# A change to a kernel

A Trainium2 kernel in raw Bass. Each change is traced through the code before it is run; then its result is given, and at the end why.

## The inputs

From the reference program:

~~~python
D_MODEL = 1024
BATCH = 1
SEQ = 1024
DEPTH = 2
DEC_BATCH = 8
DEC_SEQ = 8
PAST_LEN = 2048
PAGE_SIZE = 128
N_EVEN = (DEPTH + 1) // 2
N_ODD = DEPTH // 2
HALF_W = D_MODEL // 2
H_A = 4
DV_A = HALF_W // H_A
DK_A = DV_A // 2
RET_CHUNK = 128
RET_THETA = 10000.0
G_B = 4
DG_B = HALF_W // G_B
MLP_CHUNK = 128
H_C = 4
DK_C = 128
DV_C = HALF_W // H_C
HGRN_CHUNK = 64
HD_D = 64
HQ_D = HALF_W // HD_D
HKV_D = 2
WINDOW = 128
ROPE_THETA = 500000.0
ROT_DIM_D = HD_D // 4
N_MEM = 256
H_X = 4
HD_X = 128
D_FF = ((8 * D_MODEL // 3 + 255) // 256) * 256
CONV_W = 3
EPS = 1e-6
EVEN_SIZES = (H_A * DK_A, H_A * DK_A, H_A * DV_A, H_A * DV_A, G_B * DG_B, G_B * DG_B)
ODD_SIZES = (H_C * DK_C, H_C * DK_C, H_C * DV_C, H_C * DV_C, HQ_D * HD_D, HKV_D * HD_D, HKV_D * HD_D)
EVEN_OUT = H_A * DV_A + G_B * DG_B
ODD_OUT = H_C * DV_C + HQ_D * HD_D
kernel_name = 'hybrid_retention_gmlp_hgrn2_swa_step'
F32 = jnp.float32
~~~

The reference program's inputs, by name, type and shape:

~~~text
x_prompt: float32 [1, 1024, 1024]
x_sample: float32 [8, 8, 1024]
state_ret: float32 [1, 8, 4, 64, 128]
state_hgrn: float32 [1, 8, 4, 128, 128]
cache_swa_k: float32 [1, 8, 128, 2, 64]
cache_swa_v: float32 [1, 8, 128, 2, 64]
cache_mem_k: float32 [2, 8, 256, 4, 128]
cache_mem_v: float32 [2, 8, 256, 4, 128]
state_ffn_conv: float32 [2, 8, 2, 2816]
mem_prompt: float32 [1, 256, 1024]
norm_mix_g: float32 [2, 1024]
norm_mem_g: float32 [2, 1024]
norm_ffn_g: float32 [2, 1024]
ev_w_in: float32 [1, 1024, 2560]
ev_w_out: float32 [1, 1024, 1024]
ret_gn_g: float32 [1, 4, 128]
mlp_norm_g: float32 [1, 4, 128]
mlp_w_s: float32 [1, 4, 128, 128]
mlp_b_s: float32 [1, 4, 128]
od_w_in: float32 [1, 1024, 2816]
od_w_out: float32 [1, 1024, 1024]
hgrn_lb_logits: float32 [2, 512]
hgrn_onorm_g: float32 [1, 4, 128]
swa_qnorm_g: float32 [1, 64]
swa_knorm_g: float32 [1, 64]
swa_sinks: float32 [1, 8]
mem_w_q: float32 [2, 1024, 512]
mem_w_kv: float32 [2, 1024, 1024]
mem_qnorm_g: float32 [2, 128]
mem_knorm_g: float32 [2, 128]
mem_w_o: float32 [2, 512, 1024]
ffn_w_gate: float32 [2, 1024, 2816]
ffn_w_up: float32 [2, 1024, 2816]
ffn_conv_w: float32 [2, 3, 2816]
ffn_conv_b: float32 [2, 2816]
ffn_w_down: float32 [2, 2816, 1024]
~~~

## The kernel

This version passes the check below. Parts that the changes do not touch are left out, as marked.

~~~python
from contextlib import ExitStack
import numpy as np
import concourse.bass as bass
from concourse import mybir
F32 = mybir.dt.float32
F32R = mybir.dt.float32r
ALU = mybir.AluOpType
ACT = mybir.ActivationFunctionType
AX = mybir.AxisListType
P = 128
D = 1024
KT = D // P
SEQ, NB, NS = 1024, 8, 8
S = NB * NS
T = SEQ + S
NBLK = SEQ // P
HEADS = 4
DK_A = 64
FF = 2816
FT = FF // P
MEM = 256
WIN = 128
EPS = 1e-6
# ... lines 24 to 29 left out
    def __init__(self, sem):
        self.sem, self.base = sem, 0
    def at(self, n):
        return n + self.base
# ... lines 34 to 36 left out
    def __init__(self, sem):
        self.sem, self.n, self.term = sem, 0, None
    def now(self):
        return self.n if self.term is None else self.term + self.n
    def next(self):
        self.n += 1
        return self.now()
# ... lines 44 to 49 left out
    def __init__(self, buf=None, first=0, func=None, times=None, rows=None, residual=False, norm=None, rotate=None, into=None,
                 squares=False, heads=None, tiles=None):
        self.heads, self.tiles = heads, tiles
        self.buf, self.first, self.func, self.times, self.rows, self.residual = buf, first, func, times, rows, residual
        self.norm, self.rotate, self.into, self.squares = norm, rotate, into, squares
class Meanwhile:
    def __init__(self, vector, scalar):
        self.vector, self.scalar = vector, scalar
class Early:
    def __init__(self, loads, vector, scalar):
        self.loads, self.vector, self.scalar = loads, vector, scalar
class Lead:
    def __init__(self, srcs, gain=None, inv=None, spill=False, reload=None, arriving=None, summed=False):
        self.summed = summed
        self.srcs, self.gain, self.inv, self.spill, self.reload, self.arriving = srcs, gain, inv, spill, reload, arriving
# ... lines 65 to 69 left out
def _build(nc, io, ctx):
# ... lines 71 to 75 left out
    def count(name):
        if name not in counts:
            counts[name] = Count(sem(name))
        return counts[name]
    base = (nc.sbuf_base + 31) // 32 * 32
    slab = [0]
    def place(name, floats, dtype=F32, at=None):
# ... lines 83 to 88 left out
    X, _ = place("residual", KT * T)
    Hf, at = place("work_h", 2 * KT * T)
    HHf, _ = place("moving_hi", KT * T, F32R, at)
    HLf, _ = place("moving_lo", KT * T, F32R, at + KT * T)
    Rf, at = place("work_r", 13 * T)
    HIDH, _ = place("hidden_hi", PART * T, F32R, at)
    HIDL, _ = place("hidden_lo", PART * T, F32R, at + PART * T)
    MEMHI, _ = place("memory_hi", KT * MEM, F32R, at + 8 * T)
    MEMLO, _ = place("memory_lo", KT * MEM, F32R, at + 2048)
    Wf, at = place("work_w", 6 * D)
# ... lines 99 to 101 left out
    CST, _ = place("constants", 4 * T + 1408)
    COS, SIN, SPARE, MASK = CST[:, 0:T], CST[:, T:2 * T], tiled(CST[:, 2 * T:4 * T]), CST[:, 4 * T:4 * T + 1408]
    IDENT, ROT, ONES, ONES128, ONES64 = (place(n, P)[0] for n in ("ident", "rot", "ones1024", "ones128", "ones64"))
    GAIN, _ = place("gains", 3 * KT)
    COL, _ = place("columns", 64)
    SM, _ = place("small", 80)
    EPSC, _ = place("eps", 1)
    ONE, _ = place("one", 1)
    CENTER, _ = place("center", P)
    ctx.enter_context(nc.sbuf_tensor("slab", [P, slab[0]], F32))
    X, H, R = tiled(X), tiled(Hf), tiled(Rf)
    HH, HL, HIDH, HIDL = tiled(HHf), tiled(HLf), tiled(HIDH), tiled(HIDL)
    OT = X
    PS = ctx.enter_context(nc.psum_tensor("psum", [P, 8, 512], F32))
    OTf = X[:, :, :].rearrange("p a b -> p (a b)")
    PSf = PS[:, :, :].rearrange("p a b -> p (a b)")
    def view(flat, at, *dims):
        n = 1
        for d in dims:
            n *= d
        v = flat[:, at:at + n]
        if len(dims) == 2:
            v = v.rearrange("p (a b) -> p a b", b=dims[1])
        if len(dims) == 3:
            v = v.rearrange("p (a b c) -> p a b c", b=dims[1], c=dims[2])
        return v
    dve_own, pool_own = Chain(sem("dve_own")), Chain(sem("pool_own"))
    w_loaded = [count(f"w_loaded{s}") for s in range(2)]
    w_split = count("w_split")
    prefetched = [0]
    ahead = [False]
    tile_full, tile_free = count("tile_full"), count("tile_free")
    loaded, stored, reloaded = count("loaded"), count("stored"), count("reloaded")
    stores = [0]
    def store(eng, dst, src):
        eng.dma_start(dst, src).then_inc(stored.sem, 16)
        stores[0] += 16
# ... lines 139 to 142 left out
            def _(pool):
                for z in zero:
                    nc.gpsimd.memset(z, 0.0).then_inc(cleared.sem, 1)
            @block.sync
            def _(sp):
                if zero:
                    sp.wait_ge(cleared.sem, cleared.at(len(zero)))
                for dst, src in pairs:
                    sp.dma_start(dst, src).then_inc(loaded.sem, 16)
                sp.wait_ge(loaded.sem, loaded.at(16 * len(pairs)))
# ... lines 153 to 175 left out
    def load_weights(sp, pick, chunks, then, o=0, all_split=False):
# ... lines 177 to 180 left out
        rounds(sp, chunks, body, start=1 if prefetched[0] else 0)
# ... lines 182 to 225 left out
    squared, square_used, summed, rooted = count("squared"), count("square_used"), count("summed"), count("rooted")
    hi_made, lo_made = count("hi_made"), count("lo_made")
    arrived = [count(f"x_arrived{q}") for q in range(KT // 2)]
    SQ, ACC = [R[:, 9, :], R[:, 10, :]], R[:, 11, :]
# ... lines 230 to 246 left out
    def sum_squares(pe, bank):
        for out, (b, w) in ((PS[:, 6, :], (0, 512)), (PS[:, 7, :], (512, 512)), (PS[:, bank, 448:512], (1024, 64))):
            last = pe.matmul(out, ONES[:, :], ACC[:, b:b + w], start=True, stop=True)
        last.then_inc(summed.sem, 1)
    def onto_residual(dve, c, s, o, squares):
        dve.wait_ge(tile_full.sem, tile_full.at(c + (o + 1)))
        for ps, a, m, rows in pieces(3 * s):
# ... lines 254 to 295 left out
    def moved_in(block, pick, kt, chunks, then, lead, split_on="gpsimd", loads=(), after_split=None, first=()):
# ... lines 297 to 316 left out
        def _(pool):
            if split_on == "gpsimd":
                split_weights(nc.gpsimd, kt, chunks, skip)
            split_ahead(pool, chunks, then)
            if after_split:
                after_split(pool)
        return skip
    def products(pe, src, kt, chunks, spans, paced=None, norm=False, turn=None, o=0, summed_before=False):
# ... lines 325 to 360 left out
    def project(pick, src, kt, chunks, to, spans=SPANS, then=None, lead=None, split_on="gpsimd",
                loads=(), meanwhile=None, zero=(), early=None):
# ... lines 363 to 414 left out
                def _(dve):
                    split_weights(nc.vector, kt, chunks, skip)
# ... lines 417 to 547 left out
            def _(pe):
                for b, (srcs, dsts) in enumerate(pairs):
                    for x, v in enumerate(srcs):
                        m = v.shape[1]
                        last = pe.transpose(PS[0:m, b, x * P:(x + 1) * P], v, IDENT[:, :])
                    last.then_inc(turned.sem, 1)
            @block.scalar
            def _(act):
                for b, (srcs, dsts) in enumerate(pairs):
                    act.wait_ge(turned.sem, turned.at(b + 1))
                    m = srcs[0].shape[1]
                    ps = PS[0:m, b, 0:len(srcs) * P].rearrange("p (j n) -> p j n", n=P)
                    for dst, c in dsts:
                        act.activation(dst, ps[:, :, c], ACT.Copy)
        turned.adds(len(pairs))
    def pieces(bank, spans=SPANS):
# ... lines 564 to 566 left out
    def cut(buf, tile, a, m, rows):
        v = buf[:, bass.ds(tile, 1), a:a + m].rearrange("p a b -> p (a b)")
        return v.rearrange("p (r b) -> p r b", r=rows) if rows > 1 else v
# ... lines 570 to 574 left out
        squared, summed, rooted = count("tile_squared"), count("tile_summed"), count("tile_rooted")
        meaned, centered, scaled, turned = count("tile_meaned"), count("tile_centered"), count("tile_scaled"), count("tile_center_made")
# ... lines 577 to 639 left out
                def _(pool):
                    for t in range(n_t):
                        pool.wait_ge(scaled.sem, scaled.at(t + 1))
                        nc.gpsimd.tensor_tensor(dsts[t], srcs[t], times[t], ALU.mult)
                        if beside:
                            beside[2](pool, t)
            if loads:
                @block.sync
                def _(sp):
                    for dst, src in loads:
                        sp.dma_start(dst, src).then_inc(loaded.sem, 16)
                    sp.wait_ge(loaded.sem, loaded.at(16 * len(loads)))
                    if beside:
                        beside[3](sp)
# ... lines 654 to 664 left out
            def _(pe):
                for t, x in enumerate(tiles):
                    if t >= 2:
                        pe.wait_ge(taken.sem, taken.at(t - 1))
                    for n, (a, m) in enumerate(SPANS):
                        last = pe.matmul(PS[:, 3 * (t % 2) + n, 0:m], ROT[:, :], x[:, a:a + m], start=True, stop=True)
                    last.then_inc(rotated.sem, 1)
            @block.gpsimd
            def _(pool):
                for t, x in enumerate(tiles):
                    pool.wait_ge(rotated.sem, rotated.at(t + 1))
                    nc.gpsimd.tensor_tensor(x, x, COS[:, :], ALU.mult).then_inc(cosined.sem, 1)
# ... lines 677 to 693 left out
        def _(sp):
            for dst, src in consts:
                sp.dma_start(dst, src).then_inc(loaded.sem, 16)
            for c in range(2):
                sp.dma_start(slot(WRAW[c], KT), chunk(io["ev_w_in"][:, 512:1024], KT, c)).then_inc(w_loaded[c].sem, 16)
            prefetched[0] = 2
            sp.wait_ge(loaded.sem, loaded.at(16 * len(consts)))
# ... lines 701 to 719 left out
    env.hi_made, env.summed, env.rooted = hi_made, summed, rooted
    env.sum_squares, env.roots, env.pass_of, env.w_split = sum_squares, roots, pass_of, w_split
    env.ONES = ONES
    env.COL = COL
    env.COS = COS
    env.CST = CST
    env.EPSC = EPSC
# ... lines 727 to 734 left out
    env.Hf = Hf
    env.IDENT = IDENT
    env.MASK = MASK
    env.ONES128 = ONES128
# ... lines 739 to 742 left out
    env.PS = PS
    env.PSf = PSf
    env.R = R
    env.ROT = ROT
    env.Rf = Rf
# ... lines 748 to 756 left out
    env.count = count
    env.cut = cut
    env.dve_own = dve_own
# ... lines 760 to 766 left out
    env.store = store
    env.stored = stored
    env.stores = stores
    env.tile_norm = tile_norm
    env.view = view
# ... lines 772 to 775 left out
    env.lo_made = lo_made
# ... lines 777 to 782 left out
    env.ACC = ACC
# ... lines 784 to 792 left out
    env.tile_full = tile_full
    env.tile_free = tile_free
    def run(stage, *args, **options):
        stage(*args, **options)
# ... lines 797 to 802 left out
def _layer0(nc, io, env, run):
    g = env
    X, H, OT, R, Rf, Hf, OTf, PS, PSf, view, count, P_ = g.X, g.H, g.OT, g.R, g.Rf, g.Hf, g.OTf, g.PS, g.PSf, g.view, g.count, P
    MASK, COS, SIN, COL, SM, IDENT = g.MASK, g.COS, g.SIN, g.COL, g.SM, g.IDENT
    dve_own = g.dve_own
# ... lines 808 to 818 left out
    INV = g.SPARE[:, 1, :]
    ws = [g.columns(w_in[:, 512 * i:512 * (i + 1)], KT, 4) for i in range(5)]
    out = g.columns(io["ev_w_out"], KT, 8)
    run(g.project, ws[1][0], HHL, KT, 4, To(OT, times=INV, rows=VA), then=ws[4], lead=Lead([X[:, k, :] for k in range(KT)], gain=0, inv=INV, arriving=True), loads=tables)
    run(g.project, ws[4][0], HHL, KT, 4, To(OT, func=ACT.Gelu, times=INV, rows=VB), then=ws[0])
    centered, squared, var, rooted, rows = (count(n) for n in ("gate_centered", "gate_squared", "gate_var", "gate_rooted", "gate_rows"))
# ... lines 825 to 851 left out
        act.activation(inv, inv, ACT.Sqrt, scale=1.0 / P, bias=g.EPSC[:, 0:1]).then_inc(rooted.sem, 1)
    run(g.project, ws[0][0], HHL, KT, 4, To(R, 0, times=INV, rotate=(g.ROT, COS, SIN, OT[:, 0, :])), then=ws[2])
    run(g.project, ws[2][0], HHL, KT, 4, To(OT, 0, func=ACT.Silu, times=INV), then=ws[3], meanwhile=Meanwhile([center_rows, scale_rows, gain_rows], root_rows))
    for c in (centered, squared, var, rooted, rows):
        c.adds(1)
    run(g.project, ws[3][0], HHL, KT, 4, To(OT, 4, func=ACT.Gelu, times=INV), then=out)
# ... lines 858 to 864 left out
    def retention():
# ... lines 866 to 870 left out
        with nc.Block() as block:
            @block.tensor
            def _(pe):
# ... lines 874 to 885 left out
                for j, (a, m) in enumerate(TOK):
                    AT, KD, QD = bufs(j)
# ... lines 888 to 911 left out
            def _(dve):
                dve.memset(STATE[0], 0.0).then_inc(s_ready.sem, 1)
                def operands(j):
                    a, m = TOK[j]
                    b = 6 * (j % 2)
                    AT, KD, QD = bufs(j)
# ... lines 918 to 944 left out
            def _(act):
                for j, (a, m) in enumerate(TOK):
                    act.wait_ge(o_ready.sem, o_ready.at(j + 1))
                    act.activation(H[:, 0:4, a:a + m], PS[:, 3, :].rearrange("p (h n) -> p h n", n=P)[:, :, 0:m], ACT.Copy).then_inc(o_out.sem, 1)
# ... lines 949 to 951 left out
    def new_sample_states():
        spread, made, updated = count("spread"), count("states_made"), count("states_updated")
        VBD = view(Rf, 0, 2, NB, 256)
        KD = view(COS[:, :], 512, 2, P)
# ... lines 956 to 968 left out
            def _(pe):
                for pr in range(2):
                    pe.wait_ge(spread.sem, spread.at(pr + 1))
                    for c in range(4):
                        pe.matmul(PS[:, pr * 4 + c, :], KD[0:S, pr, :], VBD[0:S, pr, 2 * c:2 * c + 2, :].rearrange("p a b -> p (a b)"), start=True, stop=True).then_inc(made.sem, 1)
# ... lines 974 to 1003 left out
    def mix_bias(dve, t):
# ... lines 1005 to 1008 left out
        for j in steps[t]:
            a, m = TOK[j]
            dve.wait_ge(mixed.sem, mixed.at(j + 1))
            ps, tmp = PS[:, 6 + j % 2, :].rearrange("p (g t) -> p g t", t=P), mix_room(j)
# ... lines 1013 to 1026 left out
    def keep_chunk(sp):
        g.store(sp, io["chunk_v_sample"], VB[0:S, 8, :])
        sp.wait_ge(g.stored.sem, g.stored.at(g.stores[0]))
# ... lines 1030 to 1033 left out
        beside=(mix_product, mix_bias, mix_gate, keep_chunk))
    mixed.adds(9)
    mix_taken.adds(9)
# ... lines 1037 to 1043 stand in the diff
    last_turned = count("att_last_turned")
    n = len(units)
    outs, k = [], 0
    for u in units:
        k += u.last
        outs.append(k)
    def probs(u):
        return view(room, (u % 2) * 1024, 4, 256) if units[u].G > 1 else view(room, (u % 2) * 1024, 1, 256)
    def turned_probs(u):
        return view(room, 2048 + (u % 2) * 1024, 2, 4, P)
    def stat(u, k):
        return SM[:, (u % 2) * 32 + 4 * k:(u % 2) * 32 + 4 * k + 4]
# ... lines 1056 to 1058 left out
    with nc.Block() as block:
        @block.tensor
        def _(pe):
            def scores(u):
# ... lines 1063 to 1074 left out
            def outputs(u):
# ... lines 1076 to 1094 left out
        def _(dve):
            def peak(u):
# ... lines 1097 to 1100 left out
                if x.mask is not None:
                    if u >= 2:
                        dve.wait_ge(turned.sem, turned.at(u - 1))
                    p = probs(u)[0:r, :, 0:x.W]
                    dve.tensor_tensor(p, s, x.mask, ALU.add).then_inc(dve_own.sem, 1)
                    dve.wait_ge(dve_own.sem, dve_own.next())
                    s = p
# ... lines 1108 to 1114 stand in the diff
                    dve.wait_ge(dve_own.sem, dve_own.next())
                    last = dve.tensor_tensor(df, nm, x.sink, ALU.subtract)
                last.then_inc(peaked.sem, 1)
            def norm(u):
# ... lines 1119 to 1122 left out
                if x.sink is not None:
                    dve.tensor_tensor(l, l, es, ALU.add).then_inc(dve_own.sem, 1)
# ... lines 1125 to 1135 left out
        def _(act):
            def place(u):
                if units[u].last:
                    act.wait_ge(out_ready.sem, out_ready.at(u + 1))
                    units[u].place(act, 6 + units[u].bank).then_inc(out_taken.sem, 1)
            for u in range(n + 2):
                if u < n:
                    x = units[u]
                    r = x.rows
                    act.wait_ge(peaked.sem, peaked.at(u + 1))
                    if u >= 2:
# ... lines 1147 to 1153 stand in the diff
                    last.then_inc(exped.sem, 1)
                if 1 <= u <= n:
                    v = u - 1
# ... lines 1157 to 1164 left out
                if u >= 2:
                    place(u - 2)
            if turned_last:
# ... lines 1168 to 1181 stand in the diff
    def scalar(act):
        act.activation(g.view(g.MEMHI, 0, KT, MEM), MT, ACT.Copy).then_inc(halved.sem, 1)
    def vector(dve):
        dve.wait_ge(halved.sem, l + 1)
        dve.tensor_tensor(g.view(g.MEMLO, 0, KT, MEM), MT, g.view(g.MEMHI, 0, KT, MEM).bitcast(F32), ALU.subtract)
    return Early([(MT, io["memT"].rearrange("(k p) m -> p k m", p=P)),
                  (g.COL[:, 8:9], io["mem_knorm_g"][l]), (g.COL[:, 9:10], io["mem_qnorm_g"][l])], vector, scalar)
def _memory(nc, io, env, run, l):
    g = env
# ... lines 1191 to 1212 stand in the diff
        def raw(c):
            if c < 4:
                return g.slot(g.WRAW[c % 2], KT), g.chunk(w_kv, KT, c)
# ... lines 1216 to 1221 left out
        with nc.Block() as block:
            @block.sync
            def _(sp):
                def fetch(c):
                    sp.wait_ge(w_split.sem, w_split.at(c - 1))
                    dst, src = raw(c)
# ... lines 1228 to 1241 left out
            def _(pool):
                for c in range(4, 8):
                    pool.wait_ge(w_loaded[c % 2].sem, loads_done(c))
                    pool.wait_ge(full.sem, full.at(c - 1))
                    if c == 4:
                        pool.wait_ge(w_split.sem, w_split.at(4))
                    g.halve(nc.gpsimd, c % 2, KT)
                pool.wait_ge(w_loaded[0].sem, w_loaded[0].at(16 * 7))
                pool.wait_ge(full.sem, full.at(11))
                pool.wait_ge(w_split.sem, w_split.at(12))
                g.halve(nc.gpsimd, 0, 4)
            @block.tensor
            def _(pe):
# ... lines 1255 to 1260 stand in the diff
                    for k in range(KT):
                        last = g.pass_of(pe, PS[:, 3 * (c % 2), 0:MEM], (hi[:, k, :], lo[:, k, :]), (MTH[:, k, :], MTL[:, k, :]), k, KT)
                    last.then_inc(full.sem, 1)
                def query_chunk(c):
                    ready(c)
                    hi, lo = g.slot(g.WHI[c % 2], KT), g.slot(g.WLO[c % 2], KT)
                    if c == 4:
                        for k in range(KT):
                            pe.wait_ge(lo_made.sem, lo_made.at(k + 1))
# ... lines 1270 to 1275 left out
                    last.then_inc(full.sem, 1)
                def value_chunk(c):
# ... lines 1278 to 1283 stand in the diff
                        for mt in range(2):
                            a = slice(mt * P, mt * P + P)
                            last = g.pass_of(pe, PS[:, mt, :], (MTH[:, k, a], MTL[:, k, a]), (hi[:, k2, :], lo[:, k2, :]), k, KT)
# ... lines 1287 to 1302 stand in the diff
                last.then_inc(ksummed.sem, 1)
                query_chunk(5)
                pe.wait_ge(krooted.sem, krooted.at(1))
                sum_queries(0)
                query_chunk(6)
                sum_queries(1)
# ... lines 1309 to 1317 stand in the diff
                def raise_weights(c):
                    act.wait_ge(w_loaded[c % 2].sem, loads_done(c))
                    act.wait_ge(full.sem, full.at(c - 1))
                    act.activation(g.WHI[c % 2][:, 0:1024], g.WRAW[c % 2][:, 0:1024], ACT.Copy).then_inc(raised.sem, 1)
# ... lines 1322 to 1344 stand in the diff
                raise_weights(3)
                for t in range(4, KT):
                    raise_tile(t)
                act.wait_ge(free.sem, free.at(4))
                act.activation(KSQ, KEYS, ACT.Square).then_inc(ksquared.sem, 1)
# ... lines 1350 to 1367 stand in the diff
                    dve.wait_ge(raised.sem, raised.at(c if c < 4 else c - 4))
                    dve.tensor_tensor(g.WLO[c % 2][:, 0:1024], g.WRAW[c % 2][:, 0:1024], g.WHI[c % 2][:, 0:1024].bitcast(F32), ALU.subtract).then_inc(w_split.sem, 1)
                def lower_tile(t):
                    dve.wait_ge(hi_made.sem, hi_made.at(t + 1))
                    dve.scalar_tensor_tensor(g.HL[:, t, :], X[:, t, :], g.GAIN[:, KT + t:KT + t + 1], g.HH[:, t, :].bitcast(F32), ALU.mult, ALU.subtract).then_inc(lo_made.sem, 1)
                def take_keys(c):
                    dve.wait_ge(full.sem, full.at(c + 1))
                    dve.tensor_copy(KEYS[:, c * MEM:(c + 1) * MEM], PS[:, 3 * (c % 2), 0:MEM]).then_inc(free.sem, 1)
# ... lines 1376 to 1426 stand in the diff
        a = j * P
        def scores(pe, ps):
            for h in range(HEADS):
                last = pe.matmul(ps[:, h, :], Q[:, h, a:a + P], MK[:, h, :], start=True, stop=True)
            return last
        def outputs(pe, pt, bank):
            for h in range(HEADS):
                for kt in range(2):
                    last = pe.matmul(PS[:, bank, h * P:(h + 1) * P], MV[:, kt, h * P:(h + 1) * P], pt[:, kt, h, :], start=(kt == 0), stop=(kt == 1))
# ... lines 1436 to 1442 stand in the diff
        def scores(pe, ps):
            pe.wait_ge(keys_in[bt].sem, keys_in[bt].at(16))
            for h in range(HEADS):
# ... lines 1446 to 1448 left out
        def outputs(pe, pt, bank):
            pe.wait_ge(values_in[bt].sem, values_in[bt].at(16))
            for h in range(HEADS):
                for kt in range(2):
                    for b in range(4):
                        last = pe.matmul(PS[32 * b:32 * b + 32, bank, h * P:(h + 1) * P], pt[:, kt, h, 32 * b:32 * b + 32], VC[:, 2 * b + kt, h * P:(h + 1) * P],
                                         start=(kt == 0), stop=(kt == 1))
# ... lines 1456 to 1462 stand in the diff
        last.then_inc(turned.sem, 1)
    def place_samples(act, bt):
        for b in range(4):
# ... lines 1466 to 1482 stand in the diff
def _feed_forward(nc, io, env, run, l):
    g = env
    X, H, OT, R, OTf, PS, view, count, dve_own = g.X, g.H, g.OT, g.R, g.OTf, g.PS, g.view, g.count, g.dve_own
    GW = 2 + SEQ + NB * (2 + NS)
    GATE = [g.CST[:, i * GW:(i + 1) * GW] for i in range(2)]
    CONV = [g.CST[:, 2 * GW + i * T:2 * GW + (i + 1) * T] for i in range(2)]
    at = 2 * GW + 2 * T
    PAST, TAPS = (dst for dst, src in _conv_loads(g, io, l))
    KEEP = view(g.CST, at + FT * 20, FT, 18)
    INV = R[:, 12, :]
    parts, o = [], 0
    for first in range(0, FT, PART):
# ... lines 1495 to 1500 left out
        for first, tiles, o_hidden, o_down in parts:
            ws.append((_gate_and_up(g, io, l, first, tiles), KT, o_hidden))
            ws.append((g.columns(io["ffn_w_down"][l, first * P:(first + tiles) * P, :], tiles, 8), tiles, o_down))
        last = g.columns(io["od_w_in"][:, 1024:1536], KT, 4) if l == 0 else None
        return [(w, kt, o, (ws[i + 1][0] if i + 1 < len(ws) else last)) for i, (w, kt, o) in enumerate(ws)]
    def feed_forward():
        convolved, gelued, made = count("ff_convolved"), count("ff_gelued"), count("ff_made")
        full, free = g.tile_full, g.tile_free
# ... lines 1509 to 1511 left out
        with nc.Block() as block:
# ... lines 1513 to 1524 left out
            def _(pool):
                for i, ((pick, chunks), kt, o, then) in enumerate(steps()):
                    g.split_weights(nc.gpsimd, kt, chunks, skip if i == 0 else True, o)
                    g.split_ahead(pool, chunks, then, o)
            @block.tensor
            def _(pe):
                def tile_halved(k):
                    pe.wait_ge(g.lo_made.sem, g.lo_made.at(k + 1))
                for first, tiles, o_hidden, o_down in parts:
                    def tile_made(k):
                        pe.wait_ge(made.sem, made.at(first + k + 1))
                    g.products(pe, (g.HH, g.HL), KT, 2 * tiles, SPANS, None if first else tile_halved, o=o_hidden, summed_before=not first)
                    g.products(pe, (g.HIDH, g.HIDL), tiles, 8, SPANS, tile_made, o=o_down)
            @block.scalar
            def _(act):
                g.lead_scalar(act, lead)
                with act.Fori(0, FT // 2) as i:
                    for t in range(2):
                        act.wait_ge(convolved.sem, convolved.at(i * 2 + (t + 1)))
                        act.activation(CONV[t], CONV[t], ACT.Gelu).then_inc(gelued.sem, 1)
                if l == 0:
                    g.rounds(act, 8, lambda c, s, i: g.square_residual(act, c, parts[-1][3]))
            def hidden_tile(dve, i, t, first, o):
                G, C = GATE[t], CONV[t]
# ... lines 1549 to 1571 left out
                keep = KEEP[:, bass.ds(f, 1), :].rearrange("p a b -> p (a b)")
# ... lines 1573 to 1612 left out
    at = 2 * (2 + SEQ + NB * (2 + NS)) + 2 * T
# ... lines 1614 to 1617 left out
def _layer1(nc, io, env, run):
    g = env
    X, H, OT, R, Rf, Hf, OTf, PS, PSf, view, count = g.X, g.H, g.OT, g.R, g.Rf, g.Hf, g.OTf, g.PS, g.PSf, g.view, g.count
    MASK, COS, SIN, COL, SM, IDENT, SPARE = g.MASK, g.COS, g.SIN, g.COL, g.SM, g.IDENT, g.SPARE
    dve_own = g.dve_own
# ... lines 1623 to 1649 left out
            def _(act):
                act.wait_ge(peaked.sem, peaked.at(1))
                act.activation(COL[:, 16:24], COL[:, 16:24], ACT.Exp).then_inc(exped.sem, 1)
# ... lines 1653 to 1655 left out
    INV = SPARE[:, 1, :]
    ws = [g.columns(w_in[:, 512 * i:512 * (i + 1)], KT, 4) for i in range(5)]
    run(g.project, ws[2][0], HHL, KT, 4, To(OT, times=INV, rows=IC), then=ws[0], lead=Lead([X[:, k, :] for k in range(KT)], gain=0, inv=INV, spill=True, summed=True))
    run(g.project, ws[0][0], HHL, KT, 4, To(R, 0, func=ACT.Silu, times=INV), then=ws[1])
    run(g.project, ws[1][0], HHL, KT, 4, To(R, 4, func=ACT.Sigmoid, times=INV))
# ... lines 1661 to 1666 left out
    HALF = P // 2
# ... lines 1668 to 1673 left out
    def hgrn(h):
# ... lines 1675 to 1688 left out
        with nc.Block() as block:
# ... lines 1690 to 1856 left out
            def _(pe):
# ... lines 1858 to 1862 left out
                def score(lv):
# ... lines 1864 to 1866 left out
                    for j, (a, m) in enumerate(TOK if tokens(lv) == T else TOK[:-1]):
                        ps = PS[:, lv % 2, j * HALF:(j + 1) * HALF] if j < NBLK else PS[0:S, 2 + lv % 2, 0:S // 2]
# ... lines 1869 to 1892 left out
                def outputs():
# ... lines 1894 to 1945 left out
    KD, V = R[:, 8, :], R[:, 9, :]
    VD = view(Rf, T, 9, 2, P)
    KC, VC = view(Rf, T + 2304, NB, WIN), view(Rf, T + 3328, NB, 2, P)
    QZ, QC = view(Rf, T + 5376, 2, 4, P), view(Rf, T + 6400, 2, P)
    BAND, SMASK = view(MASK[:, :], 0, MEM), view(MASK[:, :], MEM, 2, 192)
# ... lines 1951 to 1967 left out
    def spread_queries():
        with nc.Block() as block:
            @block.vector
            def _(dve):
                dve.tensor_scalar(COL[:, 40:50], COL[:, 40:50], -1.0, None, ALU.mult).then_inc(dve_own.sem, 1)
                dve.wait_ge(dve_own.sem, dve_own.next())
                for bt in range(2):
                    for b in range(4):
                        a = SEQ + (bt * 4 + b) * NS
                        src = OT[:, 4:8, a:a + NS]
                        dve.tensor_copy(QC[:, bt, b * 32:(b + 1) * 32].rearrange("p (i t) -> p i t", t=NS), src)
                        dve.tensor_copy(QZ[:, bt, b, b * 32:(b + 1) * 32].rearrange("p (i t) -> p i t", t=NS), src)
    run(spread_queries)
    def prompt_unit(j, s):
        a = j * P
        first = a if j == 0 else a - P
        W = a + P - first
        r = slice(64 * s, 64 * s + 64)
        def scores(pe, ps):
# ... lines 1987 to 1989 left out
        def outputs(pe, pt, bank):
# ... lines 1991 to 1995 left out
        def place(act, bank):
            return act.activation(OT[:, 4:8, a:a + P], PS[:, bank, :].rearrange("p (i n) -> p i n", n=P), ACT.Copy)
        mask = BAND[:, MEM - W:MEM].unsqueeze(1).to_broadcast([P, 4, W])
        return Unit(P, 4, W, [(x, P) for x in range(0, W, P)], scores, outputs, place, j % 2, s == 0, s == 1, mask, SINK[:, 4 * s:4 * s + 4])
    def sample_unit(bt, s):
        r = slice(64 * s, 64 * s + 64)
        def scores(pe, ps):
# ... lines 2003 to 2005 left out
        def outputs(pe, pt, bank):
# ... lines 2007 to 2011 left out
        def place(act, bank):
            a = SEQ + bt * 32
            return act.activation(OT[:, 4:8, a:a + 32].rearrange("p i (b t) -> p i b t", t=NS),
# ... lines 2015 to 2036 stand in the diff
    half = rot // 2
    inv = (np.float32(theta) ** (-np.arange(half, dtype=np.float32) / np.float32(half))).astype(np.float32)
    pos = np.concatenate([np.arange(SEQ), np.tile(2048 + np.arange(NS), NB)]).astype(np.float32)
# ... lines 2040 to 2048 left out
def _retention_tables():
    scale = DK_A ** -0.5
# ... lines 2051 to 2175 left out
~~~

## The check

Each version is built for the chip and then run in the instruction-level simulator with its race detector on. The run must end, and the outputs must be finite and agree with the reference within bounds. A version can fail by a data race, a semaphore race, a deadlock, NaN or inf, wrong values, a read of memory that it has not written, or a refusal by the build. The simulator fills memory that was never written with NaN and refuses most reads of bytes that still belong to an earlier tile.

## Change 1, to the kernel above

~~~diff
--- before.py
+++ after.py
@@ -1037,7 +1037,7 @@
     causal.adds(2)
     run(g.project, out[0], HHL, KT, 8, To(residual=True, squares=True), then=g.columns(io["mem_w_kv"][0], KT, 8), lead=Lead([OT[:, t, :] for t in range(KT)], reload=io["xT"]),
         early=_memory_early(g, io, 0))
-def _attend(nc, g, units, scale, room, turned_last=None):
+def _attend(nc, g, units, scale, room, turned_last=None, keep=()):
     count, PS, view, Hf, SM, dve_own = g.count, g.PS, g.view, g.Hf, g.SM, g.dve_own
     scored, peaked, exped, normed, turned, pt_ready, out_ready, out_taken = (count("att_" + n) for n in (
         "scored", "peaked", "exped", "normed", "turned", "pt_ready", "out_ready", "out_taken"))
@@ -1108,7 +1108,9 @@
                 mx, nm, df = stat(u, 0)[0:r, 0:x.G], stat(u, 1)[0:r, 0:x.G], stat(u, 2)[0:r, 0:x.G]
                 dve.tensor_reduce(mx, s, AX.X, ALU.max).then_inc(dve_own.sem, 1)
                 dve.wait_ge(dve_own.sem, dve_own.next())
-                if x.sink is None:
+                if x.scales is not None:
+                    last = dve.tensor_tensor(nm, mx, x.scales[1], ALU.mult)
+                elif x.sink is None:
                     last = dve.tensor_scalar(nm, mx, -scale, None, ALU.mult)
                 else:
                     dve.scalar_tensor_tensor(nm, mx, -scale, x.sink, ALU.mult, ALU.min).then_inc(dve_own.sem, 1)
@@ -1147,7 +1149,8 @@
                         act.wait_ge(turned.sem, turned.at(u - 1))
                     for q in range(x.G):
                         src = ps_scores(u)[0:r, q, 0:x.W] if x.mask is None else probs(u)[0:r, q, 0:x.W]
-                        last = act.activation(probs(u)[0:r, q, 0:x.W], src, ACT.Exp, bias=stat(u, 1)[0:r, q:q + 1], scale=scale,
+                        last = act.activation(probs(u)[0:r, q, 0:x.W], src, ACT.Exp, bias=stat(u, 1)[0:r, q:q + 1],
+                                              scale=scale if x.scales is None else x.scales[0][:, q:q + 1],
                                               accum_out=stat(u, 4)[0:r, q:q + 1])
                     if x.sink is not None:
                         last = act.activation(stat(u, 3)[0:r, 0:x.G], stat(u, 2)[0:r, 0:x.G], ACT.Exp)
@@ -1168,14 +1171,20 @@
                 for i in range(2):
                     act.wait_ge(last_turned.sem, last_turned.at(i + 1))
                     turned_last[1](act, i)
+        if keep:
+            @block.sync
+            def _(sp):
+                for dst, src in keep:
+                    g.store(sp, dst, src)
+                sp.wait_ge(g.stored.sem, g.stored.at(g.stores[0]))
     last_turned.adds(2 if turned_last else 0)
     for c in (scored, peaked, exped, normed, turned, pt_ready, out_ready):
         c.adds(n)
     out_taken.adds(outs[-1])
 class Unit:
-    def __init__(self, rows, G, W, keys, scores, outputs, place, bank, first=True, last=True, mask=None, sink=None):
+    def __init__(self, rows, G, W, keys, scores, outputs, place, bank, first=True, last=True, mask=None, sink=None, scales=None):
         self.rows, self.G, self.W, self.keys, self.scores, self.outputs, self.place = rows, G, W, keys, scores, outputs, place
-        self.bank, self.first, self.last, self.mask, self.sink = bank, first, last, mask, sink
+        self.bank, self.first, self.last, self.mask, self.sink, self.scales = bank, first, last, mask, sink, scales
 def _memory_early(g, io, l):
     MT = g.view(g.Rf, 4096, KT, MEM)
     halved = g.count("memory_halved")
@@ -1191,22 +1200,24 @@
     X, R, Rf, Hf, PS, PSf, view, COL, CST = g.X, g.R, g.Rf, g.Hf, g.PS, g.PSf, g.view, g.COL, g.CST
     MK, MV = view(Rf, 0, HEADS, MEM), view(Rf, 1024, 2, 512)
     MTH, MTL = view(g.MEMHI, 0, KT, MEM), view(g.MEMLO, 0, KT, MEM)
-    Q, OUT, INV = R[:, 4:8, :], R[:, 9:13, :], R[:, 12, :]
-    QSQ, QROOT = CST[:, 0:T], CST[:, T:2 * T]
+    Q, OUT = R[:, 4:8, :], R[:, 9:13, :]
+    QSQ, ROWS, QSS = [CST[:, 0:SEQ], CST[:, 3200:3200 + SEQ]], CST[:, 4288:5312], view(Rf, 12 * T, HEADS, S)
+    SCALE, NEGATIVE, VAR = (view(CST, 5568 + 40 * i, NBLK + 2, HEADS) for i in range(3))
+    XS, XMEAN, SPREAD = view(CST, 5312, 2, 4, 32), CST[:, 5688:5698], view(CST, 2 * T + 768, 2, 4, 32)
     KEYS, KSQ, KROOT = CST[:, 2 * T:2 * T + 1024], CST[:, 0:1024], CST[:, T:T + 1024]
     STAGE = [CST[:, 4096 + 512 * bt:4608 + 512 * bt] for bt in range(2)]
     w_kv, w_q, w_o = io["mem_w_kv"][l], io["mem_w_q"][l], g.columns(io["mem_w_o"][l], 4, 8)
     keys_in, values_in = [g.count(f"memory_keys{bt}") for bt in range(2)], [g.count(f"memory_values{bt}") for bt in range(2)]
-    RANGES = [(0, 512), (512, 512), (1024, 64)]
     def caches(bt):
         b = slice(4 * bt, 4 * bt + 4)
         return [(view(Hf, bt * 8192, 16, MEM), io["cache_mem_kT"][l, b].rearrange("b h d m -> d (b h) m")),
                 (view(Hf, bt * 8192 + 4096, 8, 512), io["cache_mem_v"][l, b].rearrange("b (k p) n -> p (b k) n", p=P))]
     def project_memory():
         w_split, w_loaded, full, free = g.w_split, g.w_loaded, g.tile_full, g.tile_free
-        summed, rooted, hi_made, lo_made, dve_own = g.summed, g.rooted, g.hi_made, g.lo_made, g.dve_own
+        hi_made, lo_made, dve_own = g.hi_made, g.lo_made, g.dve_own
         raised, ksquared, ksummed, krooted = (g.count("mem_" + n) for n in ("w_raised", "keys_squared", "keys_summed", "keys_rooted"))
-        qsquared, qsummed, qrooted, qnormed = (g.count("mem_" + n) for n in ("q_squared", "q_summed", "q_rooted", "q_normed"))
+        qsquared, qsummed, qkept, qturned = (g.count("mem_" + n) for n in ("q_squared", "q_summed", "q_kept", "q_turned"))
+        spread, meaned, varied, rooted = (g.count("mem_" + n) for n in ("samples_spread", "x_meaned", "q_varied", "q_rooted"))
         skip = g.ahead[0]
         assert skip
         g.ahead[0] = True
@@ -1255,6 +1266,8 @@
                 def ready(c):
                     pe.wait_ge(w_split.sem, w_split.at(c + 1))
                     pe.wait_ge(free.sem, free.at(c - 1))
+                    if c >= 6:
+                        pe.wait_ge(qsquared.sem, qsquared.at(c - 5))
                 def key_chunk(c):
                     ready(c)
                     hi, lo = g.slot(g.WHI[c % 2], KT), g.slot(g.WLO[c % 2], KT)
@@ -1278,6 +1291,7 @@
                     pe.wait_ge(w_split.sem, w_split.at(c + 1))
                     if c == 8:
                         pe.wait_ge(free.sem, free.at(7))
+                        pe.wait_ge(qsquared.sem, qsquared.at(3))
                     hi, lo = (b[c % 2][:, 0:1024].rearrange("p (k n) -> p k n", n=512) for b in (g.WHI, g.WLO))
                     for k2 in range(2):
                         k = 2 * (c - 8) + k2
@@ -1287,16 +1301,29 @@
                     last.then_inc(full.sem, 1)
                 def sum_queries(t):
                     pe.wait_ge(qsquared.sem, qsquared.at(t + 1))
-                    for q, (b, w) in enumerate(RANGES):
-                        n = 3 * t + q
-                        if n >= 2:
-                            pe.wait_ge(qrooted.sem, qrooted.at(n - 1))
-                        pe.matmul(PS[:, 6 + n % 2, 0:w], g.ONES128[:, :], QSQ[:, b:b + w], start=True, stop=True).then_inc(qsummed.sem, 1)
-                g.sum_squares(pe, 5)
+                    for n in range(2):
+                        last = pe.matmul(PS[32 * t:32 * t + 32, 6 + n, :], g.ONES128[:, 0:32], QSQ[t % 2][:, n * 512:(n + 1) * 512], start=True, stop=True)
+                    last.then_inc(qsummed.sem, 1)
+                def sum_samples():
+                    for t in range(HEADS):
+                        last = pe.matmul(PS[32 * t:32 * t + 32, 2, 0:S], g.ONES128[:, 0:32], QSS[:, t, :], start=True, stop=True)
+                    last.then_inc(qsummed.sem, 1)
+                def mean_tokens():
+                    pe.wait_ge(spread.sem, spread.at(1))
+                    for j in range(NBLK + 2):
+                        block = g.ACC[:, j * P:(j + 1) * P] if j < NBLK else XS[:, j - NBLK].rearrange("p a b -> p (a b)")
+                        last = pe.matmul(PS[:, 2, S + j:S + j + 1], block, g.ONES[:, 0:1], start=True, stop=True)
+                    last.then_inc(meaned.sem, 1)
+                def turn_sums():
+                    pe.wait_ge(qkept.sem, qkept.at(1))
+                    pe.wait_ge(free.sem, free.at(8))
+                    for j in range(NBLK + 2):
+                        block = ROWS[:, j * P:(j + 1) * P] if j < NBLK else SPREAD[:, j - NBLK].rearrange("p a b -> p (a b)")
+                        last = pe.transpose(PS[:, 3 + j // 4, (j % 4) * P:(j % 4 + 1) * P], block, g.IDENT[:, :])
+                    last.then_inc(qturned.sem, 1)
                 for c in range(4):
                     key_chunk(c)
                 query_chunk(4)
-                pe.wait_ge(rooted.sem, rooted.at(1))
                 pe.wait_ge(ksquared.sem, ksquared.at(1))
                 for i in range(2):
                     last = pe.matmul(PS[:, 6 + i, :], g.ONES128[:, :], KSQ[:, i * 512:(i + 1) * 512], start=True, stop=True)
@@ -1309,9 +1336,12 @@
                 query_chunk(7)
                 sum_queries(2)
                 value_chunk(8)
+                sum_queries(3)
+                sum_samples()
+                mean_tokens()
                 value_chunk(9)
-                sum_queries(3)
                 value_chunk(10)
+                turn_sums()
                 value_chunk(11)
             @block.scalar
             def _(act):
@@ -1322,23 +1352,16 @@
                 def raise_tile(t):
                     act.activation(g.HH[:, t, :], X[:, t, :], ACT.Copy, scale=g.GAIN[:, KT + t:KT + t + 1]).then_inc(hi_made.sem, 1)
                 def square_query(t):
-                    act.wait_ge(free.sem, free.at(4 + t + 1))
-                    if t:
-                        act.wait_ge(qsummed.sem, qsummed.at(3 * t))
-                    act.activation(QSQ, R[:, 4 + t, :], ACT.Square).then_inc(qsquared.sem, 1)
-                def root_query(t):
-                    for q, (b, w) in enumerate(RANGES):
-                        n = 3 * t + q
-                        if q == 0 and t:
-                            act.wait_ge(qnormed.sem, qnormed.at(t))
-                        act.wait_ge(qsummed.sem, qsummed.at(n + 1))
-                        act.activation(QROOT[:, b:b + w], PS[:, 6 + n % 2, 0:w], ACT.Sqrt, bias=g.EPSC[:, 0:1]).then_inc(qrooted.sem, 1)
+                    act.wait_ge(full.sem, full.at(4 + t + 1))
+                    if t >= 2:
+                        act.wait_ge(qsummed.sem, qsummed.at(t - 1))
+                    b = 3 * (t % 2)
+                    act.activation(QSQ[t % 2][:, 0:768].rearrange("p (a b) -> p a b", b=384), PS[:, b:b + 2, 0:384], ACT.Square)
+                    act.activation(QSQ[t % 2][:, 768:SEQ], PS[:, b + 2, 0:256], ACT.Square)
+                    act.activation(QSS[:, t, :], PS[:, b + 2, 256:320], ACT.Square).then_inc(qsquared.sem, 1)
                 raise_weights(1)
                 raise_tile(0)
                 raise_tile(1)
-                act.wait_ge(summed.sem, summed.at(1))
-                act.activation(INV[:, 0:1024].rearrange("p (a b) -> p a b", b=512), PS[:, 6:8, :], ACT.Sqrt, bias=g.EPSC[:, 0:1])
-                act.activation(INV[:, 1024:T], PS[:, 5, 448:512], ACT.Sqrt, bias=g.EPSC[:, 0:1]).then_inc(rooted.sem, 1)
                 raise_weights(2)
                 raise_tile(2)
                 raise_tile(3)
@@ -1350,18 +1373,19 @@
                 act.wait_ge(ksummed.sem, ksummed.at(1))
                 act.activation(KROOT.rearrange("p (a b) -> p a b", b=512), PS[:, 6:8, :], ACT.Sqrt, bias=g.EPSC[:, 0:1]).then_inc(krooted.sem, 1)
                 square_query(0)
-                act.wait_ge(qnormed.sem, qnormed.at(0) + 1)
-                root_query(0)
                 square_query(1)
-                root_query(1)
                 square_query(2)
-                root_query(2)
                 raise_weights(8)
                 raise_weights(9)
                 square_query(3)
                 raise_weights(10)
-                root_query(3)
+                act.wait_ge(qsummed.sem, qsummed.at(5))
+                act.activation(ROWS.rearrange("p (a b) -> p a b", b=512), PS[:, 6:8, :], ACT.Copy)
+                act.activation(SPREAD, PS[:, 2, 0:S].rearrange("p (a b) -> p a b", b=32).unsqueeze(2).to_broadcast([P, 2, 4, 32]), ACT.Copy).then_inc(qkept.sem, 1)
                 raise_weights(11)
+                act.wait_ge(varied.sem, varied.at(1))
+                act.activation(VAR, VAR, ACT.Sqrt).then_inc(rooted.sem, 1)
+                act.activation(XMEAN[:, 0:1], g.EPSC[:, 0:1], ACT.Exp)
             @block.vector
             def _(dve):
                 def lower_weights(c):
@@ -1376,51 +1400,52 @@
                 def take_query(t):
                     dve.wait_ge(full.sem, full.at(4 + t + 1))
                     for ps, a, m, rows in g.pieces(3 * (t % 2)):
-                        last = dve.tensor_tensor(g.cut(R, 4 + t, a, m, rows), ps, INV[:, a:a + m].rearrange("p (r b) -> p r b", r=rows) if rows > 1 else INV[:, a:a + m], ALU.mult)
+                        last = dve.tensor_scalar(g.cut(R, 4 + t, a, m, rows), ps, COL[:, 9:10], None, ALU.mult)
                     last.then_inc(free.sem, 1)
-                def norm_query(t):
-                    dve.wait_ge(qrooted.sem, qrooted.at(3 * t + 3))
-                    dve.reciprocal(QROOT, QROOT).then_inc(dve_own.sem, 1)
-                    dve.wait_ge(dve_own.sem, dve_own.next())
-                    dve.scalar_tensor_tensor(R[:, 4 + t, :], R[:, 4 + t, :], COL[:, 9:10], QROOT, ALU.mult, ALU.mult).then_inc(qnormed.sem, 1)
                 lower_weights(1)
                 lower_tile(0)
                 lower_tile(1)
                 take_keys(0)
                 lower_weights(2)
-                dve.wait_ge(rooted.sem, rooted.at(1))
-                dve.reciprocal(INV, INV).then_inc(dve_own.sem, 1)
-                dve_own.next()
                 lower_tile(2)
+                lower_tile(3)
                 take_keys(1)
                 lower_weights(3)
-                for t in range(3, KT):
+                for t in range(4, KT):
                     lower_tile(t)
                     if t == 5:
                         take_keys(2)
                 take_keys(3)
+                dve.tensor_copy(XS, g.ACC[:, SEQ:T].rearrange("p (a b) -> p a b", b=32).unsqueeze(2).to_broadcast([P, 2, 4, 32])).then_inc(spread.sem, 1)
+                take_query(0)
                 dve.wait_ge(krooted.sem, krooted.at(1))
                 dve.reciprocal(KROOT, KROOT).then_inc(dve_own.sem, 1)
                 dve.wait_ge(dve_own.sem, dve_own.next())
-                dve.scalar_tensor_tensor(Rf[:, 0:1024], KEYS, COL[:, 8:9], KROOT, ALU.mult, ALU.mult).then_inc(qnormed.sem, 1)
-                take_query(0)
-                norm_query(0)
+                dve.scalar_tensor_tensor(Rf[:, 0:1024], KEYS, COL[:, 8:9], KROOT, ALU.mult, ALU.mult)
                 take_query(1)
-                norm_query(1)
                 take_query(2)
-                norm_query(2)
                 lower_weights(8)
+                lower_weights(9)
                 take_query(3)
-                lower_weights(9)
                 lower_weights(10)
-                norm_query(3)
+                dve.wait_ge(meaned.sem, meaned.at(1))
+                dve.tensor_scalar(XMEAN, PS[:, 2, S:S + NBLK + 2], EPS, EPS * EPS, ALU.mult, ALU.add).then_inc(dve_own.sem, 1)
+                dve.wait_ge(dve_own.sem, dve_own.next())
                 lower_weights(11)
+                dve.wait_ge(qturned.sem, qturned.at(1))
+                sums = PSf[:, 3 * 512:3 * 512 + (NBLK + 2) * P].rearrange("p (j h i) -> p j h i", h=HEADS, i=32)[:, :, :, 0]
+                dve.tensor_tensor(VAR, sums, XMEAN.unsqueeze(2).to_broadcast([P, NBLK + 2, HEADS]), ALU.add).then_inc(varied.sem, 1)
+                dve.wait_ge(rooted.sem, rooted.at(1))
+                dve.reciprocal(VAR, VAR).then_inc(dve_own.sem, 1)
+                dve.wait_ge(dve_own.sem, dve_own.next())
+                dve.tensor_scalar(SCALE, VAR, HD_X ** -0.5, None, ALU.mult)
+                dve.tensor_scalar(NEGATIVE, VAR, -HD_X ** -0.5, None, ALU.mult)
                 dve.wait_ge(full.sem, full.at(12))
                 dve.tensor_copy(MV, PS[:, 0:2, :]).then_inc(free.sem, 4)
         g.counted(12)
         g.prefetched[0] = 2
-        for c, n in ((hi_made, KT), (lo_made, KT), (summed, 1), (rooted, 1), (raised, 7), (ksquared, 1), (ksummed, 1), (krooted, 1),
-                     (qsquared, 4), (qsummed, 12), (qrooted, 12), (qnormed, 5)):
+        for c, n in ((hi_made, KT), (lo_made, KT), (raised, 7), (ksquared, 1), (ksummed, 1), (krooted, 1), (qsquared, 4), (qsummed, 5),
+                     (qkept, 1), (qturned, 1), (spread, 1), (meaned, 1), (varied, 1), (rooted, 1)):
             c.adds(n)
     run(project_memory)
     def prompt_unit(j):
@@ -1436,7 +1461,7 @@
             return last
         def place(act, bank):
             return act.activation(OUT[:, :, a:a + P], PS[:, bank, :].rearrange("p (h n) -> p h n", n=P), ACT.Copy)
-        return Unit(P, HEADS, MEM, [(0, P), (P, P)], scores, outputs, place, j % 2)
+        return Unit(P, HEADS, MEM, [(0, P), (P, P)], scores, outputs, place, j % 2, scales=(SCALE[:, j, :], NEGATIVE[:, j, :]))
     def sample_unit(bt, bank):
         KC, VC = view(Hf, bt * 8192, 16, MEM), view(Hf, bt * 8192 + 4096, 8, 512)
         a = SEQ + 32 * bt
@@ -1456,7 +1481,7 @@
             return last
         def place(act, bank):
             return act.activation(STAGE[bt], PS[:, bank, :], ACT.Copy)
-        return Unit(P, HEADS, MEM, [(0, P), (P, P)], scores, outputs, place, bank)
+        return Unit(P, HEADS, MEM, [(0, P), (P, P)], scores, outputs, place, bank, scales=(SCALE[:, NBLK + bt, :], NEGATIVE[:, NBLK + bt, :]))
     def turn_samples(pe, bt, turned):
         for h in range(HEADS):
             last = pe.transpose(PS[:, 4 + bt, h * P:(h + 1) * P], STAGE[bt][:, h * P:(h + 1) * P], g.IDENT[:, :])
@@ -1466,17 +1491,10 @@
             a = SEQ + 32 * bt + NS * b
             act.activation(OUT[:, :, a:a + NS], PS[:, 4 + bt, :].rearrange("p (h n) -> p h n", n=P)[:, :, 40 * b:40 * b + NS], ACT.Copy)
     run(_attend, nc, g, [prompt_unit(j) for j in range(NBLK)] + [sample_unit(0, 0), sample_unit(1, 1)], HD_X ** -0.5, CST,
-        turned_last=(turn_samples, place_samples))
+        turned_last=(turn_samples, place_samples),
+        keep=[(io["mem_kT_prompt"][l].rearrange("h d m -> d h m"), MK), (io["mem_v_prompt"][l].rearrange("(k p) n -> p k n", p=P), MV)])
     for c in (*keys_in, *values_in):
         c.adds(16)
-    def keep_memory():
-        with nc.Block() as block:
-            @block.sync
-            def _(sp):
-                g.store(sp, io["mem_kT_prompt"][l].rearrange("h d m -> d h m"), MK)
-                g.store(sp, io["mem_v_prompt"][l].rearrange("(k p) n -> p k n", p=P), MV)
-                sp.wait_ge(g.stored.sem, g.stored.at(g.stores[0]))
-    run(keep_memory)
     run(g.project, w_o[0], (g.HH, g.HL), 4, 8, To(residual=True, squares=True), then=_gate_and_up(g, io, l, 0, PART), lead=Lead([OUT[:, h, :] for h in range(HEADS)]),
         loads=_conv_loads(g, io, l))
 HD_X = 128
@@ -2015,22 +2033,15 @@
                                   PS[:, bank, 0:P].rearrange("p (b i t) -> p i b t", i=4, t=NS), ACT.Copy)
         return Unit(P, 1, WIN + S, [(0, WIN), (WIN, S)], scores, outputs, place, bt, s == 0, s == 1,
                     SMASK[:, bt, :].unsqueeze(1), SINKR[:, s:s + 1])
+    window = [(io["swa_kT_prompt"], KD[:, SEQ - WIN:SEQ]),
+              (io["swa_kT_sample"][:, :, WIN - NS:WIN], KD[:, SEQ:T].rearrange("p (b t) -> p b t", t=NS)),
+              (io["swa_kT_sample"][:, :, 0:WIN - NS], KC[:, :, NS:WIN])]
+    for s in range(2):
+        c = slice(64 * s, 64 * s + 64)
+        window += [(io["swa_v_prompt"][:, c], VD[:, NBLK - 1, s, c]), (io["swa_v_sample"][0:WIN - NS, :, c], VC[NS:WIN, :, s, c]),
+                   (io["swa_v_new"][:, c], VD[0:S, 8, s, c])]
     run(_attend, nc, g, [prompt_unit(j, s) for j in range(NBLK) for s in range(2)] + [sample_unit(bt, s) for bt in range(2) for s in range(2)],
-        64 ** -0.5, Hf)
-    def keep_window():
-        with nc.Block() as block:
-            @block.sync
-            def _(sp):
-                g.store(sp, io["swa_kT_prompt"], KD[:, SEQ - WIN:SEQ])
-                g.store(sp, io["swa_kT_sample"][:, :, WIN - NS:WIN], KD[:, SEQ:T].rearrange("p (b t) -> p b t", t=NS))
-                g.store(sp, io["swa_kT_sample"][:, :, 0:WIN - NS], KC[:, :, NS:WIN])
-                for s in range(2):
-                    c = slice(64 * s, 64 * s + 64)
-                    g.store(sp, io["swa_v_prompt"][:, c], VD[:, NBLK - 1, s, c])
-                    g.store(sp, io["swa_v_sample"][0:WIN - NS, :, c], VC[NS:WIN, :, s, c])
-                    g.store(sp, io["swa_v_new"][:, c], VD[0:S, 8, s, c])
-                sp.wait_ge(g.stored.sem, g.stored.at(g.stores[0]))
-    run(keep_window)
+        64 ** -0.5, Hf, keep=window)
     run(g.project, out[0], HHL, KT, 8, To(residual=True, squares=True), then=g.columns(io["mem_w_kv"][1], KT, 8), lead=Lead([OT[:, t, :] for t in range(KT)], reload=io["yT"]),
         early=_memory_early(g, io, 1))
 def _rope_tables(heads, dim, rot, theta):
~~~

### Trace

1. The hunks, in order.
- `_attend` gains `keep`, a sync body that stores and waits. `Unit` gains `scales`. The DVE makes `nm` by multiplying `mx` with `x.scales[1]`, and the ACT exp takes `x.scales[0][:, q:q+1]` as its scale.
- `_memory` buffers: INV and QROOT go. QSQ is doubled, and ROWS, QSS, SCALE, NEGATIVE, VAR, XS, XMEAN and SPREAD come in.
- PE: `ready` waits on `qsquared` for c>=6. `sum_squares` goes. `sum_queries` writes quadrants of banks 6 and 7. New are `sum_samples` and `mean_tokens` (bank 2) and `turn_sums` (banks 3 to 5).
- ACT: `square_query` reads PSUM, `root_query` goes, and ROWS, SPREAD and one VAR root come in.
- DVE: INV and `norm_query` go, `take_query` applies only COL 9, and XS, XMEAN, VAR, SCALE and NEGATIVE are made.
- The `adds` list changes. `keep_memory` and `keep_window` become `keep` lists.

2. Arithmetic. Before, q·inv was normalised with eps, where inv = 1/sqrt(m+eps) and m is the mean of x². The same factor on raw q is 1/sqrt(mean(q²) + eps·(m+eps)). `tensor_scalar(XMEAN, ..., EPS, EPS * EPS, ALU.mult, ALU.add)` gives eps·m + eps², so the sum in VAR is right. The gain stays in Q, and 128^-0.5 goes into SCALE. SCALE is positive, so max times NEGATIVE is still the right bias.

3. CST offsets, with T=1088 and size 5760: KSQ 0..1024, KROOT 1088..2112, KEYS 2176..3200, QSQ[0] 0..1024, QSQ[1] 3200..4224, ROWS 4288..5312, XS 5312..5568, SCALE/NEGATIVE/VAR 5568..5688, XMEAN 5688..5698, SPREAD 2944..3200. Attention uses 0..4096 and STAGE 4096..5120, so SCALE and NEGATIVE survive it.
SPREAD lies on the tail of KEYS. Can ACT overwrite keys before DVE reads them? SPREAD follows `qsummed.at(5)`. The PE reaches that after `query_chunk(7)`, which waits `free.at(6)`, that is `take_query(1)`, issued after the KEYS read on the FIFO DVE. Ordered.
QSQ[0] lies on KSQ: ACT waited `ksummed` first. QSQ reuse at t=2 and t=3 waits `qsummed` 1 and 2, the right buffers.

4. Rf. QSS is 13056..13312, the old INV row. ACC is row 11 (11968..13056). MEMHI is 8704..10752 and MEMLO 2048..4096, so ACC stays whole until `mean_tokens`. Q starts at 4352. No printed writer touches ACC in this block.

5. Semaphores, by hand. Key chunks bring `full` and `free` to 4. Chunk 6 needs free 5, qsquared 1; chunk 7 needs free 6, qsquared 2; chunk 8 needs free 7, qsquared 3. ACT runs squares 0, 1, 2, raises 8 and 9 (full 7, 8), square 3 (full 8, qsummed 2), raise 10 (full 9). DVE's `lower_weights(9)` before `take_query(3)` needs raise 9, which needs only chunk 7. Value chunk 8 does not need `take_query(3)`. The PE then sums query 3 (qsquared 4) and the samples (qsummed 5), takes means (spread 1) and runs chunk 9. ACT copies ROWS, SPREAD, then raise 11 with full 10. DVE passes `meaned` before lower 11. `turn_sums` waits qkept and free 8, both reached before lower 11 is needed by chunk 11. VAR, root and reciprocal then finish. No cycle appears. The new counts 4, 5, 1, 1, 1, 1, 1, 1 match the increments.
The early move of `lower_tile(3)` needs hi_made 4, which ACT gives after raise 2 (full 1). It closes.

6. PSUM contents. `sum_queries(t)` starts in quadrant t of banks 6 and 7, and the Trainium skill's PSUM page limits a start's clearing to the quadrants written. The KROOT read of these banks is closed by `krooted`. Bank 2 is free at chunk 8 through free 7 and qsquared 3. Banks 3 to 5 are free at `turn_sums`: `free.at(8)` for DVE, and qsquared 4 already waited for ACT.

7. Layout. Row 32t+i of ROWS holds head t, so the transposed column h·32 is head h and `[:, :, :, 0]` picks it; ten blocks fill 1280 contiguous floats from bank 3. For samples, SPREAD and XS repeat 32 tokens four times, giving row 32b+token, the same row order that `32 * b` output partitions and `40 * b` columns use. Shapes [P,10,4] agree.
The square pieces 384+384+256 prompt columns, then 64 sample columns, assume SPANS of 384, 384, 320; its definition is left out, but 256:320 ending at token 1088 is consistent.

8. Do ACT and DVE share a bank? `square_query(t)` and `take_query(t)` both wait `full.at(4 + t + 1)` and read banks 3·(t%2)..+2. Nothing orders these reads. The Trainium skill's PSUM page says two engines on one bank and quadrant collide on the chip, reads against reads included. Both only read, so no data hazard in bytes exists; a check that models banks for reads would refuse it.

9. A second sharing, in bank 2: `sum_samples` raises qsummed to 5, then `mean_tokens` writes columns 64..73 while ACT may read columns 0..63 for SPREAD. The bytes are disjoint, yet a PE write and an ACT read of one bank are unordered. DVE's XMEAN read may overlap the same ACT read. This stays open: it turns on whether the detector works by bytes or by bank, which no printed line shows.

10. DVE chain: each `dve_own` increment pairs with one `next`; the INV pair is gone whole. VAR is reciprocated in place, waited, then read twice. ACT's closing Exp into XMEAN comes after `varied`, so the DVE reader is done.

11. Stores. MK, MV, KD, VD, KC and VC are only read during their attention blocks; `place` writes OUT rows 9 to 12, STAGE or OT. MK ends at 1024 and MV at 2048, outside OUT. The sync body waits for all stores before the next block. `scales` defaults to None for window units, so that path is unchanged.

12. Operand legality. `scale` as a [P,1] SBUF pointer is allowed on ACT. DVE's VAR add has one PSUM input. The four-dimensional broadcast copies on ACT and DVE have three free dims. The 32-row matmul outputs start at 0, 32, 64 and 96.

13. Weighing. Values, waits and lifetimes hold. The riskiest new byte access, SPREAD over KEYS, is closed by `free.at(c - 1)` at chunk 7. The remaining danger is the bank sharing of steps 8 and 9, real on the chip; if the detector counts banks, a race is met first. Since every overlapping byte is ordered or only read, a pass is forecast with moderate confidence.

Verdict before the run: it passes the check (chance of passing: 60 in 100).

### Result

The version failed with a data race.

~~~text
PsumBankConflict: PSUM bank conflict (core 0): Activation READ(psum) and the earlier DVE READ(psum) both use PSUM bank 0, partitions 0-31, and nothing orders them: the earlier instruction is DVE instruction #230 and engine Activation is only synchronized with DVE instructions through #228.
Prior Instruction I-3988 : DVE TensorScalarPtr wait:S[tile_full]>=49 out=[dt.float32@work_r_53_set+4352:[[14144, 128], [1, 768]]] in=[dt.float32@psum_set:[[4096, 128], [512, 2], [1, 384]], dt.float32@columns_72_set+9:[[64, 128], [1, 1]]] op0=AluOpType.mult reverse0=False op1=AluOpType.bypass reverse1=False apply_transpose=False is_tensor_scalar_addr=False is_scalar_tensor_tensor=False is_tensor_tensor_scan=False negate_second_output=False 
Current Instruction I-3919 : ACT Activation wait:S[tile_full]>=49 out=[dt.float32@constants_65_set:[[5760, 128], [1, 768]]] in=[dt.float32@psum_set:[[4096, 128], [512, 2], [1, 384]], 0, 1, 0] func=ActivationFunctionType.Square 
~~~

## Trying a fix

Step 8 found it: DVE #230, `take_query(0)` writing `work_r` +4352, and ACT's `square_query(0)` both wait `tile_full` 49. ACT is synchronized only through #228. A repair must order these reads, and also step 9's PE, ACT and DVE accesses to bank 2.

~~~diff
--- before.py
+++ after.py
@@ -1353,5 +1353,5 @@
                     act.activation(g.HH[:, t, :], X[:, t, :], ACT.Copy, scale=g.GAIN[:, KT + t:KT + t + 1]).then_inc(hi_made.sem, 1)
                 def square_query(t):
-                    act.wait_ge(full.sem, full.at(4 + t + 1))
+                    act.wait_ge(free.sem, free.at(4 + t + 1))
                     if t >= 2:
                         act.wait_ge(qsummed.sem, qsummed.at(t - 1))
@@ -1381,4 +1381,5 @@
                 raise_weights(10)
                 act.wait_ge(qsummed.sem, qsummed.at(5))
+                act.wait_ge(meaned.sem, meaned.at(1))
                 act.activation(ROWS.rearrange("p (a b) -> p a b", b=512), PS[:, 6:8, :], ACT.Copy)
                 act.activation(SPREAD, PS[:, 2, 0:S].rearrange("p (a b) -> p a b", b=32).unsqueeze(2).to_broadcast([P, 2, 4, 32]), ACT.Copy).then_inc(qkept.sem, 1)
@@ -1430,4 +1431,5 @@
                 lower_weights(10)
                 dve.wait_ge(meaned.sem, meaned.at(1))
+                dve.wait_ge(qkept.sem, qkept.at(1))
                 dve.tensor_scalar(XMEAN, PS[:, 2, S:S + NBLK + 2], EPS, EPS * EPS, ALU.mult, ALU.add).then_inc(dve_own.sem, 1)
                 dve.wait_ge(dve_own.sem, dve_own.next())
~~~

Each square now follows the `free` increment of its `take_query`. In bank 2, `mean_tokens` precedes ACT's SPREAD copy, and `qkept` precedes DVE's XMEAN read. The new waits close no cycle: raise 9 precedes square 3, while `take_query(3)` precedes lower 10, and `qkept` needs neither XMEAN nor lower 11. No count changes. What remains is a fault hidden behind the first, such as the CST tail's use in left-out lines, or values never yet compared. Chance of passing: 85 in 100.

The patched version failed with a semaphore race.

~~~text
SemaphoreRace: DVE (I-4002) increments semaphore 104:w_split from 52 to 53 and is not ordered after SP (I-3343)'s wait for it >= 52, which can be met by Pool (I-3379) (incremented it to 52) and also by this update: on hardware the wait may pass after either.
~~~

### A second try, on top of the first

The first fault is gone; one that it hid now shows. SP's wait for 52, met by Pool's increment to 52, fits `fetch(9)` waiting `w_split.at(8)`, with Pool's split of chunk 7 as the eighth. DVE I-4002, to 53, is then `lower_weights(8)`. That needs raise 8, which needs `full.at(7)`, chunk 6, hence only seven splits; so it may increment before Pool does. The PE's `ready(7)` could take it for chunk 7 as well. Before change 1, `norm_query(2)` ordered it: its roots followed `sum_queries(2)`, after `query_chunk(7)`. Dropping that call set it off. The DVE must follow Pool's eighth split, best by a wait at the handover, as Pool waits `at(4)` and `at(12)` at the other two.

~~~diff
--- before.py
+++ after.py
@@ -1426,4 +1426,5 @@
                 take_query(1)
                 take_query(2)
+                dve.wait_ge(w_split.sem, w_split.at(8))
                 lower_weights(8)
                 lower_weights(9)
~~~

Every later DVE increment of `w_split` now follows the eight that SP and the PE count, so neither wait can be met by the wrong one. Pool's split of chunk 7 needs its load and `full.at(6)`, nothing that the DVE does after `take_query(2)`, so no cycle arises. No count changes. All three handovers between Pool and DVE are now guarded. The remaining risk is a later fault, in the attention stores or the values, that the early stops hid. Chance of passing: 84 in 100.

The patched version passed the check.

The passing run confirms that ordering the three engines in banks 0 to 5 and guarding `w_split` satisfies the check; the patched version was not run on a chip. The bank 2 hunks were not tested alone.

It cures both faults. It gives up overlapped query reads and the ROWS copy beside `mean_tokens`. The DVE's `meaned` wait is redundant after `qkept`.

"Dropping that call set it off" is incomplete: `root_query(2)` before `raise_weights(8)` also gave that order. The lines that call `fetch` are left out, so `fetch(9)` is inferred from the counts.

## Why change 1 failed

The deciding rule is on the Trainium skill's PSUM page: two engines may not be in one bank and quadrant unordered, reads against reads included. Before change 1, `square_query` waited on `free` and squared `R[:, 4 + t, :]` in SBUF, so ACT did not read the query products in PSUM.

The second fault has its own rule. An increment that a wait did not count but that could also meet it is safe only if it is ordered after that wait or after the increments that the wait counted. The split of chunk 8 had neither order. Before the change two paths gave it: `norm_query(2)` on the DVE, and `root_query(2)`, which ACT ran before `raise_weights(8)`. Both followed `sum_queries(2)`, which the PE issues after chunk 7.

A chip would be harmed if the bank reads overlapped: that page measured ScalarE-read with VectorE-read raising the collision error, with mostly wrong data.

The trace in hindsight. Step 8 found the exact pair, cited the page that forbids it, then set it aside as "no data hazard in bytes". Step 13 let that outweigh the rule, wrote that "Values, waits and lifetimes hold", which was false of the waits, and forecast a pass. The check refused two reads of one bank that nothing ordered, so the two identical `full.at(4 + t + 1)` waits decided the case.

Step 9 left bank 2 open as a matter of bytes or banks; the same page says banks. The patched version orders those accesses with `meaned` and `qkept`.

Step 5 missed the second fault, which the first try's run showed. It looked for cycles and counts, but `w_split` is raised by both Pool and DVE, and it did not ask whether chunk 8's increment could come before chunk 7's.

To carry over. When an ACT or DVE operand moves from SBUF to PSUM, list every other engine on that bank and quadrant and require an ordering wait even between two reads. When a removed block contained waits, check which shared-semaphore increments they kept in order.
